# A change to a kernel

A Trainium2 kernel in Tile. Each change is traced through the code before it is run; then its result is given, and at the end why.

## The inputs

From the reference program:

~~~python
D_MODEL = 1024
BATCH = 1
SEQ = 512
DEPTH = 1
D_MIX = D_MODEL
MLA_HEADS = 4
MLA_NOPE = 128
MLA_ROPE = 64
MLA_QK = MLA_NOPE + MLA_ROPE
MLA_V = 128
MLA_Q_LORA = 384
MLA_KV_LORA = 256
DIFF_HEADS = 4
DIFF_DQK = 64
DIFF_DV = 2 * DIFF_DQK
IN_MLA = MLA_Q_LORA + MLA_KV_LORA + MLA_ROPE
IN_DIFF_Q = DIFF_HEADS * 2 * DIFF_DQK
IN_DIFF_V = DIFF_HEADS * DIFF_DV
IN_COLS = IN_MLA + 2 * IN_DIFF_Q + IN_DIFF_V
ROPE_THETA = 10000.0
Q_BLOCK = 128
RMS_EPS = 1e-6
PEER_HEADS = 8
PEER_NKEYS = 128
PEER_EXPERTS = PEER_NKEYS * PEER_NKEYS
PEER_DK_HALF = 128
PEER_TOPK = 16
PEER_CHUNK = 128
ADA_INIT = 0.2
DEPTH_2 = 2
N_A_LAYERS = DEPTH_2 // 2
N_B_LAYERS = DEPTH_2 - N_A_LAYERS
EPS = 1e-6
EXPAND = 2
CONV_D = EXPAND * D_MODEL
CONV_WIDTH = 3
N_HEADS = 16
HEAD_DIM = D_MODEL // N_HEADS
N_KV_GROUPS = 4
HEADS_PER_GROUP = N_HEADS // N_KV_GROUPS
ATTN_D = N_HEADS * HEAD_DIM
KV_D = N_KV_GROUPS * HEAD_DIM
N_BRANCH = 3
N_KV_STREAMS = 6
ROT_DIM = HEAD_DIM // 4
CMP_BLOCK = 32
def setup_inputs(seed=0):
    out = dict(first_inputs(seed))
    for name, value in second_inputs(seed + 1).items():
        if name != "x":
            out[name + "_2"] = value
    return out
def setup_inputs(seed=0):
    import zlib
    import numpy as np
    out = dict(_drawn_inputs(seed))
    spreads = {}
    factors = {'norm1_g': 8.0,
     'mla_q_lat_g': 8.0,
     'mla_w_q_up': 3.76,
     'mla_kv_lat_g': 8.0,
     'mla_q_g': 8.0,
     'mla_k_g': 8.0,
     'diff_q_g': 8.0,
     'diff_k_g': 8.0,
     'diff_lq1': 62.761,
     'diff_lk1': 6.235,
     'diff_lq2': 5.731,
     'diff_lk2': 2.947,
     'diff_subln_g': 8.0,
     'norm2_g': 8.0,
     'a_norm_2': 5.342,
     'kv_norm_2': 64.0,
     'cmp_pos_k_2': 58.207,
     'cmp_pos_v_2': 30.624,
     'b_norm_2': 64.0,
     'final_norm_2': 29.814}
    for name, (base, spread) in spreads.items():
        noise = np.random.default_rng([zlib.crc32(name.encode()), seed]).standard_normal(out[name].shape)
        drawn = base * np.exp(spread * noise) if base else spread * noise
        out[name] = __import__('jax').numpy.asarray(drawn.astype(out[name].dtype))
    for name, factor in factors.items():
        out[name] = (out[name] * factor).astype(out[name].dtype)
    return out
~~~

## The kernel

This version passes the check below. Parts that the changes do not touch are left out, as marked.

~~~python
import math
from contextlib import ExitStack
import numpy as np
import concourse.bass as bass
import concourse.tile as tile
from concourse import mybir
from concourse._compat import with_exitstack
F32 = mybir.dt.float32
F32R = mybir.dt.float32r
BF = mybir.dt.bfloat16
I32 = mybir.dt.int32
U32 = mybir.dt.uint32
AF = mybir.ActivationFunctionType
OP = mybir.AluOpType
AX = mybir.AxisListType
PSUM = bass.MemoryType.PSUM
DRAM = bass.MemoryType.DRAM
P = 128
S = 512
NT = S // P
D = 1024
KD = D // P
EPS = 1e-6
# ... lines 24 to 33 stand in the diff
QA = (0, 1, 2, 3)
QB = (3, 0, 2, 1)
GRP_V = list(range(32 - NGA, 32)) + list(range(32 - NGA))
QZ = [(k, m) for k in ("b_q", "b_z") for m in range(KD)]
# ... lines 38 to 40 left out
ALL = slice(0, S)
HALVES = (slice(0, HALF), slice(HALF, S))
class Ctx:
    LOAD_AHEAD = 2
    SPLIT_AHEAD = 1
    def __init__(self, tc, a):
# ... lines 47 to 55 left out
        self.ge = self.act = self.norm = self.psp = None
        self.behind = []
        self.credit = self.credit2 = 0
    def add_unit(self, key, src, n):
        self.pos[key] = len(self.units)
        self.units.append((key, src, n))
    def _load(self, i):
        key, src, n = self.units[i]
        if self.vring is not None and key[0] == "V":
# ... lines 65 to 69 left out
        if len(src.shape) == 3:
            view = view.rearrange("p (a b) -> p a b", a=src.shape[1])
        self.load = self.nc.sync.dma_start(view, src)
        if self.load_after is not None:
            self.in_turn(self.load, self.load_after)
        self.raw[i] = t
    def _split(self, i):
        key, _, n = self.units[i]
        r = self.raw.pop(i)
        hi, lo = self.spare.pop(key, None) or [self.wpool.tile([P, 1024], F32R, name=n, bufs=3) for n in ("whi", "wlo")]
        self.first = first = self.nc.scalar.activation(hi[:, :n], r[:, :n], AF.Copy)
        self.last = self.nc.vector.tensor_tensor(lo[:, :n], r[:, :n], hi[:, :n].bitcast(F32), op=OP.subtract)
        if self.behind:
            for op, prev in zip((first, self.last), self.behind.pop(0)):
                if prev is not None:
                    self.in_turn(op, prev)
        self.hl[i] = (hi, lo)
    def ahead(self, key):
        i = self.pos[key]
        while self.loaded < len(self.units):
            ahead = VB - 1 if self.vring is not None and self.units[self.loaded][0][0] == "V" else self.LOAD_AHEAD + 1
# ... lines 91 to 94 left out
        while self.split < min(i + self.SPLIT_AHEAD + 1, len(self.units)):
# ... lines 96 to 98 left out
    def get(self, key, pump=3.0):
        i = self.ahead(key)
        self.pump(pump)
        self.pump2(self.rate2)
        return self.hl.pop(i)
    def later(self, gen):
        self.bg.append(gen)
    def pump(self, n):
        self.credit = self._work(self.bg, self.credit + n)
    def in_turn(self, op, prev=None):
        self.tc.add_manual_dep(op.ins, (prev or self.last).ins.name,
                               mybir.DependencyInfo(mybir.DependencyClass.NoSync, mybir.DependencyReason.DATA),
                               reason="pace")
    def later2(self, gen):
        self.bg2.append(gen)
    def pump2(self, n):
        self.credit2 = self._work(self.bg2, self.credit2 + n)
    def _work(self, gens, n):
        while n > 0 and gens:
            try:
                n -= next(gens[0]) or 0
            except StopIteration:
                gens.pop(0)
        return min(n, 0)
    def drain2(self):
        while self.bg2:
            self.credit2 = self._work(self.bg2, 1.0)
    def new_x(self):
        self.xscope = ExitStack()
        pool = self.xscope.enter_context(self.tc.tile_pool(name="xr", bufs=1, side="right"))
        self.ctx.push(self.xscope)
        return pool.tile([P, KD, S], F32, name="xres")
    def drain_to(self, n):
        while len(self.bg) > n:
            self.credit = self._work(self.bg, 1.0)
    def drain(self):
        while self.bg:
            self.credit = self._work(self.bg, 1.0)
# ... lines 137 to 142 left out
    def gemm_w(self, key, out, act, k0=0, start=True, stop=True, pump=3.0):
        hi, lo = self.get(key, pump)
        for k in range(KD):
            c = slice(k * P, (k + 1) * P)
            self.mm3(out, (hi[:, c], lo[:, c]), (act[0][:, k0 + k, :], act[1][:, k0 + k, :]),
                     start and k == 0, stop and k == KD - 1)
    def gemm_halves(self, jobs, act, done=None, after=None):
        ahead, self.SPLIT_AHEAD = self.SPLIT_AHEAD, 0
        jobs = [(o, [(self.get(key), k0) for key, k0 in us]) for o, us in jobs]
        self.products = []
        self.SPLIT_AHEAD = ahead
        for ts in HALVES:
            for j, (o, us) in enumerate(jobs):
                for i, ((hi, lo), k0) in enumerate(us):
                    for k in range(KD):
                        cc = slice(k * P, (k + 1) * P)
                        self.mm3(o[:, ts], (hi[:, cc], lo[:, cc]), (act[0][:, k0 + k, ts], act[1][:, k0 + k, ts]),
                                 i == 0 and k == 0, i == len(us) - 1 and k == KD - 1)
                        self.products.append(self.product)
# ... lines 162 to 179 left out
        self.nc.scalar.activation(out, ssq, AF.Sqrt, bias=self.eps, scale=1.0 / n)
# ... lines 181 to 190 left out
    def add(self, acc, w, k):
        s = self.cs[:, k:k + 1]
        if k == 0:
            return self.c.nc.vector.tensor_scalar(acc, w, s, None, op0=OP.mult)
        return self.c.nc.vector.scalar_tensor_tensor(acc, w, s, acc, op0=OP.mult, op1=OP.add)
    def later(self, j, room, ps, behind=None):
# ... lines 197 to 211 left out
    return bass.AP(tensor=ap.tensor, offset=ap.offset, ap=[[0, n]] + list(ap.ap))
def load_consts(c):
    nc, a = c.nc, c.a
    cp = c.cpool
    c.ident = cp.tile([P, P], F32, name="ident")
# ... lines 217 to 235 left out
class Norm:
    def __init__(self, c, psp, x):
        self.c, self.x = c, x
        self.bank = lambda: psp.tile([P, S], F32, name="ps")
        self.scope = ExitStack()
        c.ctx.push(self.scope)
        self.pool = self.scope.enter_context(c.tc.tile_pool(name="norm", bufs=1, side="right"))
        self.acc = self.pool.tile([P, S], F32, name="acc")
        self.r = self.pool.tile([P, S], F32, name="r")
        self.rows = slice(0, P)
# ... lines 246 to 289 left out
        self.rows = slice(0, 1)
        nc.scalar.activation(self.acc[0:1, :], row[0:1, :], AF.Copy)
        return self.finish(ALL)
    def scale(self, k, ts, g, sh, act):
# ... lines 294 to 306 left out
        self.c.last = nc.vector.scalar_tensor_tensor(act[1][:, k, :], x, g[:, k:k + 1], hi.bitcast(F32), op0=OP.mult,
                                                     op1=OP.subtract)
# ... lines 309 to 318 left out
def phase_a(c, xres, mod):
    tc, nc, a = c.tc, c.nc, c.a
    with tc.tile_pool(name="pa", bufs=1) as pool, ExitStack() as scope, ExitStack() as pscope:
        psp = pscope.enter_context(tc.tile_pool(name="psa", bufs=7, space=PSUM))
# ... lines 323 to 332 left out
        norm = Norm(c, psp, xres).whole()
        first = held["vM"].rearrange("p (h j) n -> p h j n", h=2)
        two = [pool.tile([P, NT, 768], F32, name="raw", bufs=2).rearrange("p t n -> p (t n)") for _ in range(2)]
        ring = [t[:, i * D:(i + 1) * D] for i in range(3) for t in two]
# ... lines 337 to 341 left out
        for hf in range(2):
            for k in range(KD):
                w = ring[(hf * KD + k) % len(ring)].rearrange("p (j n) -> p j n", j=2)
                src = a["ada_w"][k * P:(k + 1) * P, 0:2 * D].rearrange("p (j n) -> p j n", j=2)
# ... lines 346 to 435 left out
        def transposes(src, nblk, put):
            for b0 in range(0, nblk, 4):
                n = min(4, nblk - b0)
                pt = psp.tile([P, S], F32, name="ps") if psx is None else psx.tile([P, S], F32, name="s", bufs=SA)
# ... lines 440 to 444 left out
        def lat(name, raw, N, g, nb):
# ... lines 446 to 461 left out
            def src(i):
# ... lines 463 to 471 left out
        def heads64(raw, ssq, rs, G, n0=0):
            junk = pool.tile([P, 768], F32, name="nsq", bufs=2)
            for tb in range(NT):
                nc.scalar.activation(junk[:, :G * 64], raw[:, tb, n0:n0 + G * 64], AF.Square)
                nc.vector.tensor_reduce(ssq[:, tb, :], junk[:, :G * 64].rearrange("p (g d) -> p g d", g=G),
                                        axis=AX.X, op=OP.add)
# ... lines 478 to 480 left out
        def rot_heads(raw, rs, G, tab, n0=0, dst=None):
# ... lines 482 to 486 left out
        def diff_qk(name, raw, tab):
# ... lines 488 to 491 left out
            dst = held["qT" if name == "dq" else "kT"]
# ... lines 493 to 552 left out
        def kpe():
            ssq = pool.tile([P, NT, 1], F32, name="ssqp")
            rs = pool.tile([P, NT, 1], F32, name="rsp")
            yield from heads64(raw_kv, ssq, rs, 1, 256)
            yield 1.5
            kp2 = pool1.tile([P, NT, 2, 64], F32, name="kp2")
            yield from rot_heads(raw_kv, rs, 1, rt_mk, 256, lambda tb: [kp2[:, tb, i:i + 1, :] for i in range(2)])
            transposes(lambda i: kp2[:, i, :, :].rearrange("p a b -> p (a b)"), NT,
                       lambda b0, n, pt: nc.scalar.activation(kpeT, pt, AF.Copy))
            yield 1.5
# ... lines 563 to 583 left out
        for i in range(2):
            nc.vector.scalar_tensor_tensor(junk, lqk[:, 2 * i, :], 1.0, lqk[:, 2 * i + 1, :], op0=OP.mult,
                                           op1=OP.mult, accum_out=lam[:, i:i + 1])
# ... lines 587 to 589 left out
        scope.close()
        def bg(step):
            c.pump(A1)
        pool2 = scope.enter_context(tc.tile_pool(name="pa2", bufs=1))
        mixed = (pool.tile([P, KD, S], F32R, name="act_hi"), pool.tile([P, KD, S], F32R, name="act_lo"))
        c.drain2()
        pscope.close()
        psx = pscope.enter_context(tc.tile_pool(name="psat", bufs=1, space=PSUM))
        od = pool2.tile([P, NT, 4, P], F32, name="od")
# ... lines 599 to 604 stand in the diff
            ss = [psx.tile([P, S], F32, name="s", bufs=SA)[:, :n] for _ in range(2)]
            for i in range(2):
                r_ = slice(i * 64, i * 64 + 64)
                nc.tensor.matmul(ss[i], dT["dq"][r_, h, qb * P:n], dT["dk"][r_, h, :n], start=True, stop=False)
# ... lines 609 to 611 left out
        def d_p(j, ss):
            n = (jobs[j][1] + 1) * P
            mx = pool2.tile([P, 2], F32, name="amx", bufs=4)
            sm = pool2.tile([P, 2], F32, name="asm", bufs=4)
            rs = pool2.tile([P, 2], F32, name="ars", bufs=8)
            p1, p2 = [pool2.tile([P, S], F32, name="aP", bufs=4)[:, :n] for _ in range(2)]
            for p, s_, i in ((p1, ss[0], 0), (p2, ss[1], 1)):
                nc.vector.tensor_reduce(mx[:, i:i + 1], s_, axis=AX.X, op=OP.max, negate=True)
                nc.scalar.activation(p, s_, AF.Exp, bias=mx[:, i:i + 1], scale=1.0, accum_out=sm[:, i:i + 1])
# ... lines 621 to 625 left out
        def d_t(j, p):
            n = (jobs[j][1] + 1) * P
            pt = psx.tile([P, S], F32, name="pt", bufs=PA)
            for b in range(n // P):
                nc.tensor.transpose(pt[:, b * P:(b + 1) * P], p[:, b * P:(b + 1) * P], c.ident)
            w = pool2.tile([P, S], F32, name="aT", bufs=3)
            nc.scalar.activation(w[:, :n], pt[:, :n], AF.Copy)
# ... lines 633 to 637 left out
        def d_o(j, w):
# ... lines 639 to 642 left out
            nc.scalar.activation(od[:, qb, h, :], o, AF.Copy, scale=r1_of[j])
            jk = pool2.tile([P, P], F32, name="oj", bufs=2)
            nc.scalar.activation(jk, od[:, qb, h, :], AF.Square, accum_out=ssqo[:, qb * 4 + h:qb * 4 + h + 1])
# ... lines 646 to 648 left out
        for h in range(4):
            transposes(lambda i: raw_mq[:, i, h * 192:h * 192 + 128], NT,
                       lambda b0, n, pt: nc.scalar.activation(qT[:, h, :], pt, AF.Copy))
            transposes(lambda i: raw_mk[:, i, h * P:(h + 1) * P], NT,
                       lambda b0, n, pt: nc.vector.tensor_copy(kT[:, h, :], pt))
        qpT = pool2.tile([P, 2, S], F32, name="qpT")
# ... lines 655 to 696 left out
        psp = pscope.enter_context(tc.tile_pool(name="psao", bufs=8, space=PSUM))
        spool = scope.enter_context(tc.tile_pool(name="spare", bufs=1))
        c.norm = norm = Norm(c, psp, xres)
        def add(m, o, ts):
            nc.vector.scalar_tensor_tensor(xres[:, m, ts], o[:, ts], mod[:, 16 + m:17 + m], xres[:, m, ts], op0=OP.mult,
                                           op1=OP.add)
            norm.square(m, ts, m == 0)
# ... lines 704 to 714 left out
        c.gemm_halves([(outs[m], [(("w_out", m), 0)]) for m in range(AL, KD)], mixed, lambda j, o, ts: add(AL + j, o, ts),
                      lambda ts: norm.finish(ts) if ts == HALVES[0] else None)
# ... lines 717 to 736 left out
class Act:
    def __init__(self, c):
        scope = ExitStack()
        c.ctx.push(scope)
        self.pool = scope.enter_context(c.tc.tile_pool(name="act", bufs=1))
    def two(self, dtype=F32R):
        return tuple(self.pool.tile([P, KD, S], dtype, name="act", bufs=2) for _ in range(2))
class Banks:
    NAMES = ("s", "s", "s", "s", "pt", "pt", "o", "z")
    def __init__(self, pool):
        self.pool, self.i = pool, 0
    def tile(self, shape, dtype, name="ps", bufs=None):
        if name == "ps":
            name = self.NAMES[self.i % len(self.NAMES)]
            self.i += 1
        return self.pool.tile(shape, dtype, name=name, bufs=self.NAMES.count(name))
def open_psum(c):
    c.pscope = ExitStack()
    c.ctx.push(c.pscope)
    c.psp = Banks(c.pscope.enter_context(c.tc.tile_pool(name="psc", bufs=1, space=PSUM)))
    return c.psp
CAND = [(0, 1, 16, 0), (1, 2, 8, 16), (2, 3, 5, 24), (3, 4, 4, 29), (4, 5, 3, 33), (5, 8, 2, 36), (8, 16, 1, 42)]
NCAND = 50
LOWEST = -3.0e38
def phase_peer(c, xres, xscope, mod):
# ... lines 762 to 781 stand in the diff
        yG = gpool.tile([P, D], F32, name="yG")
# ... lines 783 to 790 stand in the diff
        def done(j, o, ts):
            if ts == HALVES[0] and j == 0:
                norm.finish(HALVES[1], c.products[FJ])
            if ts == HALVES[0] and j == NF - 1:
                scale(HALVES[1])
        scale(HALVES[0])
        c.behind = [norm.marks[0]] * 3
        first = [psp.tile([P, S], F32, name="mm", bufs=3) for _ in range(NF)]
        c.gemm_halves([(o, [(("peer_q", hp), 0)]) for hp, o in enumerate(first)], act, done)
        applied = norm.marks[-1][1]
# ... lines 801 to 812 stand in the diff
            nc.vector.match_replace(tmp, vals[:, 0:8], src, LOWEST)
            nc.vector.max(vals[:, 8:16], tmp)
            nc.vector.max_index(idx[:, 8:16], vals[:, 8:16], tmp)
        def keys16(hp, s_):
            for tb in (3, 0, 1, 2):
                tmp = pool.tile([P, P], F32, name="stmp", bufs=2)
                top16(sv[:, tb, hp // 2, hp % 2, :], si[:, tb, hp // 2, hp % 2, :], s_[:, tb * P:(tb + 1) * P], tmp)
                yield 1.3
        def select(tb):
# ... lines 822 to 824 left out
            nc.vector.tensor_scalar(i1s, fi[:, :, 0, :], float(P), None, op0=OP.mult)
            cand = pool.tile([P, 8, NCAND], F32, name="cand", bufs=1)
            cidx = pool.tile([P, 8, NCAND], F32, name="cidx", bufs=1)
            yield 0.4
            for dst, A, B in ((cand, sv[:, tb, :, 0, :], sv[:, tb, :, 1, :]), (cidx, i1s, fi[:, :, 1, :])):
                for a0, a1, nb, o in CAND:
                    na = a1 - a0
                    if na == 1:
                        nc.vector.tensor_tensor(dst[:, :, o:o + nb], A[:, :, a0:a1].to_broadcast([P, 8, nb]),
                                                B[:, :, 0:nb], op=OP.add)
                    elif nb == 1:
                        nc.vector.tensor_tensor(dst[:, :, o:o + na], A[:, :, a0:a1],
                                                B[:, :, 0:1].to_broadcast([P, 8, na]), op=OP.add)
                    else:
                        for a_ in range(a0, a1):
                            oo = o + (a_ - a0) * nb
                            nc.vector.tensor_tensor(dst[:, :, oo:oo + nb], A[:, :, a_:a_ + 1].to_broadcast([P, 8, nb]),
                                                    B[:, :, 0:nb], op=OP.add)
                yield 1.2
            fv = pool.tile([P, 8, 16], F32, name="fv", bufs=1)
            fp = pool.tile([P, 8, 16], U32, name="fp", bufs=1)
            for h in range(8):
                tmp = pool.tile([P, P], F32, name="stmp", bufs=2)
                top16(fv[:, h, :], fp[:, h, :], cand[:, h, :], tmp[:, :NCAND])
                if h % 2:
# ... lines 850 to 856 stand in the diff
            sm = pool.tile([P, 8], F32, name="gss", bufs=1)
            nc.vector.tensor_reduce(sm, g, axis=AX.X, op=OP.add)
            nc.vector.reciprocal(sm, sm)
# ... lines 860 to 865 stand in the diff
                nc.vector.tensor_tensor(hot, fpf[:, h, :, None].to_broadcast([P, 16, NCAND]),
                                        iob[:, None, :].to_broadcast([P, 16, NCAND]), op=OP.is_equal)
# ... lines 868 to 955 stand in the diff
                for tb in range(NT):
                    nc.tensor.matmul(sp[:, tb * P:(tb + 1) * P], qT[:, tb * P:(tb + 1) * P], skT[:, hp, :], start=True,
                                     stop=True)
                s_ = pool.tile([P, S], F32, name="s_", bufs=2)
                nc.scalar.activation(s_, sp, AF.Copy)
                c.later(keys16(hp, s_))
            return f
        def rows_of_h():
            for hf in range(2):
                pt = psp.tile([P, S], F32, name="tp", bufs=1)
                for k in range(4):
                    kk = 4 * hf + k
                    hs = pool.tile([P, P], F32, name="stmp", bufs=2)
                    nc.vector.tensor_tensor(hs, act[0][:, kk, ND:S].bitcast(F32), act[1][:, kk, ND:S].bitcast(F32),
                                            op=OP.add)
# ... lines 971 to 977 stand in the diff
        c.later(c.ada.later(5, lambda: yG, g2ps, applied))
        for hp in range(16):
            if hp < NF:
# ... lines 981 to 984 left out
            qT = pool.tile([P, S], F32, name="qT", bufs=2)
            nc.scalar.activation(qT, o, AF.Copy)
            if pend:
# ... lines 988 to 994 stand in the diff
        for grp in range(32):
            ga = gpool.tile([P, 4, ND], F32, name="ga", bufs=NGA)
            for j in range(4):
# ... lines 998 to 1003 stand in the diff
                nc.gpsimd.dma_start(Ad[grp], ga.rearrange("p j t -> p (j t)"))
# ... lines 1005 to 1011 stand in the diff
        c.vring = [t.rearrange("p k t -> p (k t)")[:, i * 1024:(i + 1) * 1024] for t in c.act.two(F32) for i in range(4)]
        vpool = vscope.enter_context(tc.tile_pool(name="pv", bufs=1))
# ... lines 1014 to 1027 stand in the diff
                grps[grp] = ga
            gates_of[grp] = gg
        def weight(i):
            g, j = divmod(i, 4)
            if j == 0:
                for grp in order[g:g + 2]:
                    if grp not in gates_of:
# ... lines 1035 to 1045 stand in the diff
            wq[i] = (hi, lo)
        weight(0)
        for i in range(P):
            if i + 1 < P:
                weight(i + 1)
            if i >= 112 and i % 2 == 0:
                k = (i - 112) // 2
                c.in_turn(nc.sync.dma_start(xres2[:, k, :], xd[:, k, :]), c.load)
            c.pump2(GV)
            if i < P - 1:
                ws = [(i, *c.get(("V", i), 0), wq.pop(i))]
# ... lines 1057 to 1059 left out
            else:
                c.drain2()
                ahead, c.SPLIT_AHEAD = c.SPLIT_AHEAD, 0
                ws = held + [(i, *c.get(("V", i), 0), wq.pop(i))]
                c.SPLIT_AHEAD = ahead
            for m in (3, 4, 5, 6, 7, 0, 1, 2) if i < P - 1 else range(KD):
                cc = slice(m * P, (m + 1) * P)
                for e, hi, lo, w in ws:
                    c.mm3(y[m][:, 0:ND], (hi[:, cc], lo[:, cc]), w, e == 0, e == P - 1)
                if i == P - 1:
                    nc.tensor.transpose(y[m][:, ND:S], yG[:, m * P:(m + 1) * P], c.ident)
                    nc.vector.scalar_tensor_tensor(xres2[:, m, :], y[m], mod[:, 40 + m:41 + m], xres2[:, m, :],
                                                   op0=OP.mult, op1=OP.add)
        c.vring = None
# ... lines 1074 to 1080 stand in the diff
        c.add_unit(("U", e), c.a["peer_u"][e], 1024)
    for i in range(P):
        c.add_unit(("V", i), v[:, 4 * GRP_V[i // 4] + i % 4, :], 1024)
def phase_conv(c, xres):
    tc, nc, a = c.tc, c.nc, c.a
    act = c.cact = c.act.two()
    psp = c.psp
    with tc.tile_pool(name="cv", bufs=1) as pool:
# ... lines 1089 to 1094 left out
        norm = Norm(c, psp, xres)
        for k in range(KD):
            norm.bare(k, c.gain["a_norm"], act)
        c.behind = [norm.marks[i] if i is not None else (None, None) for i in CH]
        r2 = norm.pool.tile([P, S], F32, name="r2")
# ... lines 1100 to 1103 left out
        def half2(j, t, z):
            sz = pool.tile([P, S], F32, name="sz", bufs=2)
            nc.vector.tensor_tensor(sz, z, norm.r, op=OP.mult)
# ... lines 1107 to 1109 left out
        for j in range(16):
            cc = block(1, j)
            u = block(2, j)
            if j == 0:
                for k in range(KD):
                    norm.square(k, ALL, k == 0, c.first)
                b = block(0, j)
                norm.finish(ALL)
                nc.vector.tensor_tensor(r2, norm.r, norm.r, op=OP.mult)
# ... lines 1119 to 1126 left out
            nc.vector.tensor_tensor(t, t, norm.r, op=OP.mult)
# ... lines 1128 to 1132 left out
        norm.scope.close()
        c.norm = norm = Norm(c, psp, xres)
# ... lines 1135 to 1148 left out
def phase_nsa(c, xres, xscope, out):
    tc, nc, a = c.tc, c.nc, c.a
    SCALE = 64.0 ** -0.5
    with ExitStack() as nscope, ExitStack() as scope0, ExitStack() as scope:
# ... lines 1153 to 1161 left out
        gates = pool.tile([P, NT, 48], F32, name="gates")
# ... lines 1163 to 1172 left out
        psp = c.psp
        p1 = scope.enter_context(tc.tile_pool(name="ns1", bufs=1))
        kscope = ExitStack()
        pk = kscope.enter_context(tc.tile_pool(name="nsk", bufs=1))
        norm, act = c.norm, c.cact
# ... lines 1178 to 1201 left out
        def rope_d(o, scale, r=None):
# ... lines 1203 to 1224 left out
        def hidden(kv):
# ... lines 1226 to 1244 left out
            bias = p1.tile([P, 2], F32, name="cbias", bufs=2)
# ... lines 1246 to 1275 left out
        o1 = gemm(("w_kv", 2, 1))
# ... lines 1277 to 1281 left out
        o1 = gemm(("w_kv", 3, 1))
# ... lines 1283 to 1289 left out
        for tb in range(NT):
# ... lines 1291 to 1310 left out
        def put_q(m, o):
# ... lines 1312 to 1322 left out
            ev = e.rearrange("p (t h) n -> p t (h n)", h=2)
# ... lines 1324 to 1333 left out
            gv = gates.rearrange("p t (h b) -> p t h b", b=3)[:, :, 2 * m:2 * m + 2, 0]
# ... lines 1335 to 1338 left out
        def turn_c(m, e):
            pt = psp.tile([P, S], F32, name="ps")
# ... lines 1341 to 1370 left out
        with tc.tile_pool(name="nsx", bufs=1) as p1:
# ... lines 1372 to 1374 left out
        p1 = scope.enter_context(tc.tile_pool(name="ns3", bufs=1))
# ... lines 1376 to 1378 left out
        norm = Norm(c, psp, xres)
        def add(m, o, ts):
            nc.vector.tensor_tensor(xres[:, m, ts], o[:, ts], xres[:, m, ts], op=OP.add)
            norm.square(m, ts, m == 0)
# ... lines 1383 to 1398 left out
def attend(c, pool, psp, Q, Khi, Klo, V, vbd, pcT, gates, sz, gate):
# ... lines 1400 to 1407 left out
    def f_s(j, st):
        m, qb, i = jobs[j]
        h, g, n = 2 * m + i, m // 2, (qb + 1) * P
        ss, one = both(psp, "s", n)
# ... lines 1412 to 1417 left out
    def f_p(j, st):
        m, qb, i = jobs[j]
        h, n = 2 * m + i, (qb + 1) * P
        ss, one = st
# ... lines 1422 to 1436 left out
    def f_t(j, p):
        m, qb, i = jobs[j]
        n = (qb + 1) * P
        pts, one = both(psp, "pt", n)
# ... lines 1441 to 1444 left out
        for dst, src in zip(ws, pts) if one is None else [(w1, one)]:
            nc.scalar.activation(dst, src, AF.Copy)
        return ws
    def f_o(j, ws):
# ... lines 1449 to 1454 left out
        if i == 0:
            rr = slice(64 * (m % 2), 64 * (m % 2) + 64)
            nc.tensor.matmul(o[:, t], vbd[rr, g, :], pcT[rr, g, t], start=True, stop=False, skip_group_check=True)
        rr = slice(64 * i, 64 * i + 64)
# ... lines 1459 to 1468 left out
    credit = 0
    def step_z():
# ... lines 1471 to 1475 left out
        steps = gate(todo.pop(0), psp.tile([P, S], F32, name="z"), pool)
        next(steps)
        return True
    def bg(step):
        nonlocal credit
        credit += ZR
        while credit >= 1 and step_z():
            credit -= 1
# ... lines 1484 to 1498 left out
def tile_kernel(ctx, tc, a, out):
    c = Ctx(tc, a)
    c.ctx = ctx
    c.cpool = ctx.enter_context(tc.tile_pool(name="consts", bufs=1))
    c.wpool = ctx.enter_context(tc.tile_pool(name="weights", bufs=1))
    load_consts(c)
# ... lines 1505 to 1510 stand in the diff
    xres = phase_peer(c, xres, c.xscope, mod)
    phase_conv(c, xres)
    phase_nsa(c, xres, c.xscope, out)
def _layout(i):
    f = {}
    n = lambda x: np.ascontiguousarray(x)
# ... lines 1517 to 1529 left out
    f["kv_up"] = n(i["mla_w_kv_up"][0].reshape(2, P, 4, 2, P).transpose(3, 1, 0, 2, 4)).reshape(2, P, 1024)
    f["w_out"] = stat(i["w_out"][0])
    f["gains"] = n(np.stack([cols(i[k].reshape(-1)) for k in ("norm2_g", "a_norm_2", "kv_norm_2", "b_norm_2",
                                                              "final_norm_2")], 1))
# ... lines 1534 to 1541 stand in the diff
    kv = i["w_kv_2"].reshape(D, 6, 256)
    f["w_kv"] = stat(n(kv[:, [0, 1, 2, 4]].reshape(D, 1024)))
    f["w_kv_v"] = n(kv[:, [3, 5]].reshape(D, 512))
    f["cmp_w1"] = n(np.stack([i["cmp_w1_k_2"], i["cmp_w1_v_2"]]))
    f["cmp_w2"] = n(np.stack([np.concatenate([i["cmp_w2_k_2"]] * 2, 1), np.concatenate([i["cmp_w2_v_2"]] * 2, 1)]))
    f["cmp_pos"] = n(np.stack([cols(i["cmp_pos_k_2"].reshape(-1)), cols(i["cmp_pos_v_2"].reshape(-1))]))
    b = i["b_w_in_2"][0]
    f["b_q"] = stat(n(b[:, :1024]))
    f["b_gate"] = stat(n(np.pad(b[:, 1024:1072], ((0, 0), (0, 80)))))[0]
    f["b_z"] = stat(n(b[:, 1072:]))
    f["b_out"] = stat(i["b_w_out_2"][0])
# ... lines 1553 to 1559 stand in the diff
    inv2 = (np.float32(500000.0) ** (-np.arange(0, 16, 2, dtype=np.float32) / np.float32(16))).astype(np.float32)
    ang2 = (np.arange(S, dtype=np.float32)[:, None] * inv2[None, :]).astype(np.float32)
    cs, sn = np.cos(ang2).T.astype(np.float32), np.sin(ang2).T.astype(np.float32)
    r16 = np.zeros((P, 2, S), np.float32)
    r16[:, 0] = 1.0
    sw = np.zeros((P, P), np.float32)
# ... lines 1566 to 1571 left out
    t_ = np.arange(S).reshape(NT, P).T[:, :, None]
    n_ = np.arange(64)[None, None, :] % 32
    f["cmask"] = ((16 * n_ + 31 <= t_) & (n_ < 31)).astype(np.float32)
    f["rope64"] = np.ascontiguousarray(t.reshape(NT, P, 64).transpose(1, 0, 2))
    return f
OUT_SHAPE = (KD, P, S)
def kernel(**inputs):
    import concourse.bacc as _bacc
    from concourse.bass_utils import run_bass_kernel_spmd as _run
    nc = _bacc.Bacc("TRN2", target_bir_lowering=False, num_devices=1)
    arrays, aps = {}, {}
    laid = _layout({k: np.asarray(v) for k, v in inputs.items()})
    laid.update(_constants())
    for name, v in laid.items():
        arrays[f"in_{name}_dram"] = v
        aps[name] = nc.dram_tensor(f"in_{name}_dram", v.shape, mybir.dt.from_np(v.dtype), kind="ExternalInput").ap()
# ... lines 1588 to 1592 left out
    return np.ascontiguousarray(got.reshape(D, S).T)[None]
~~~

## The check

Each version is built for the chip and then run in the instruction-level simulator with its race detector on. The run must end, and the outputs must be finite and agree with the reference within bounds. A version can fail by a data race, a semaphore race, a deadlock, NaN or inf, wrong values, a read of memory that it has not written, or a refusal by the build. The simulator fills memory that was never written with NaN and refuses most reads of bytes that still belong to an earlier tile. Tile gives a tile its slot at its first write; tiles of one tag take their slots in the order in which the code first writes them, while other ready work may be reordered; a deadlock over slots is found when the kernel is built.

## Change 1, to the kernel above

~~~diff
--- before.py
+++ after.py
@@ -24,10 +24,20 @@
 NEG = -1e30
 ND = 384
 A1, A2, A4, A5, A6 = 1.5, 3.0, 1.2, 2.0, 1.2
-GU, BU, GUL, BUL, GV = 1.6, 2.4, 1.6, 2.4, 1.6
+GU = 1.6
+BU = 2.4
+GUL = 1.6
+BUL = 2.4
+GV = 1.6
 ZR = 1.0
+ZN = 256
+ZS = 4
 SA, PA, OA = 4, 2, 2
-VB, GB, NGA, W1, FO = 8, 3, 2, 4, 8
+VB, GB, W1, FO = 8, 3, 4, 8
+NGA = 4
+UV = 3
+SEL = (0, 3, 1, 2)
+SC = 3.0
 AL, NL, NF, FJ = 4, 3, 3, 1
 SP0, SP1 = 4, 2
 CH = (None, 3, 5)
@@ -599,6 +609,14 @@
         ssqo = pool.tile([P, NT * 4], F32, name="ssqo")
         jobs = [(h, qb) for h in range(4) for qb in QA]
         O = {}
+        zero = pool2.tile([P, ZN], F32, name="zero")
+        nc.vector.memset(zero, 0.0)
+        for g in c.G:
+            g = g.rearrange("(p i) t -> p (i t)", p=P)
+            n = P * P // ZS
+            for i in range(ZS):
+                nc.gpsimd.dma_start(g[:, i * n:(i + 1) * n].rearrange("p (r n) -> p r n", n=ZN),
+                                    zero[:, None, :].to_broadcast([P, n // ZN, ZN]))
         def d_s(j, st):
             h, qb = jobs[j]
             n = (qb + 1) * P
@@ -762,20 +780,17 @@
     tc, nc, a = c.tc, c.nc, c.a
     stack = ExitStack()
     dram = stack.enter_context(tc.tile_pool(name="spill", bufs=1, space=DRAM))
-    NC_ = ND // 32
-    Gd = dram.tile([NC_, P, P * 32], F32, name="Gd")
     Ad = [dram.tile([P, 4 * ND], F32, name=f"Ad{g}") for g in range(32)]
     xd = dram.tile([P, KD, S], F32, name="xd")
     nc.gpsimd.dma_start(xd, xres)
     act = c.act.two()
     gpool = stack.enter_context(tc.tile_pool(name="pg", bufs=1))
-    with ExitStack() as gscope, ExitStack() as psc, ExitStack() as vscope, ExitStack() as hscope, \
-            ExitStack() as sscope, ExitStack() as rscope:
-        gcpool = gscope.enter_context(tc.tile_pool(name="pgc", bufs=1))
+    with ExitStack() as psc, ExitStack() as vscope, ExitStack() as hscope, \
+            ExitStack() as sscope:
         pool = hscope.enter_context(tc.tile_pool(name="pe", bufs=1))
         psp = psc.enter_context(tc.tile_pool(name="pse", bufs=1, space=PSUM))
-        iof = pool.tile([P, P], F32, name="iof")
-        nc.scalar.dma_start(iof, a["iota128"])
+        iof = pool.tile([P, NCAND + 1], F32, name="iof")
+        nc.scalar.dma_start(iof, a["iota"])
         iob = pool.tile([P, NCAND], BF, name="iob")
         nc.vector.tensor_copy(iob, iof[:, 0:NCAND])
         hG = gpool.tile([P, D], F32, name="hG")
@@ -783,8 +798,9 @@
         eiG = gpool.tile([P, P], I32, name="eiG")
         gG = gpool.tile([P, P], F32, name="gG")
         aG = gpool.tile([P, P], F32, name="aG")
+        wG = gpool.tile([P, P], F32, name="wG")
         ge, norm = c.ge, c.norm
-        norm.bank = lambda: psp.tile([P, S], F32, name="gp", bufs=2)
+        norm.bank = lambda: psp.tile([P, S], F32, name="np", bufs=2)
         def scale(ts):
             for k in range(KD):
                 norm.scale(k, ts, ge, mod[:, 24:32], act)
@@ -801,12 +817,10 @@
         norm.scope.close()
         xscope.close()
         pool = sscope.enter_context(tc.tile_pool(name="pe1", bufs=1))
-        rpool = rscope.enter_context(tc.tile_pool(name="pr", bufs=1, side="right"))
         skT = pool.tile([P, 16, P], F32, name="skT")
         nc.scalar.dma_start(skT, a["sub_keys"])
         sv = pool.tile([P, NT, 8, 2, 16], F32, name="sv")
         si = pool.tile([P, NT, 8, 2, 16], U32, name="si")
-        idxT = rpool.tile([P, 3, ND], F32, name="idxT")
         def top16(vals, idx, src, tmp):
             nc.vector.max(vals[:, 0:8], src)
             nc.vector.max_index(idx[:, 0:8], vals[:, 0:8], src)
@@ -850,7 +864,7 @@
                     yield 1.6
             fpf = pool.tile([P, 8, 16], BF, name="fpf", bufs=1)
             nc.vector.tensor_copy(fpf, fp)
-            g = pool.tile([P, 8, 16], F32, name="gsm", bufs=1)
+            g = pool.tile([P, 8, 16], F32, name="gsm", bufs=4)
             nc.vector.tensor_tensor(g, fv, fv[:, :, 0:1].to_broadcast([P, 8, 16]), op=OP.subtract)
             nc.scalar.activation(g, g, AF.Exp)
             yield 0.5
@@ -860,6 +874,8 @@
             nc.vector.tensor_tensor(g, g, sm[:, :, None].to_broadcast([P, 8, 16]), op=OP.mult)
             yield 0.6
             e = pool.tile([P, 8, 16], F32, name="eidx", bufs=1)
+            dense = tb * P < ND
+            at = pool.tile([P, 8, 16], I32, name="at", bufs=3) if dense else eiG.rearrange("p (h j) -> p h j", h=8)
             for h in range(8):
                 hot = pool.tile([P, 16, NCAND], BF, name="dechot", bufs=1)
                 oh = pool.tile([P, 16, NCAND], F32, name="decoh", bufs=1)
@@ -868,88 +884,57 @@
                 nc.vector.tensor_tensor(oh, hot, cidx[:, h, None, :].to_broadcast([P, 16, NCAND]), op=OP.mult)
                 yield 1.8
                 nc.vector.tensor_reduce(e[:, h, :], oh, axis=AX.X, op=OP.add)
+                if dense:
+                    nc.vector.tensor_scalar(at[:, h, :], e[:, h, :], float(P), iof[:, NCAND:], op0=OP.mult, op1=OP.add)
+                    scatters.append((tb, g, at, h))
                 yield 0.9
-            gv = g.rearrange("p h j -> p (h j)")
-            ev = e.rearrange("p h j -> p (h j)")
-            if tb * P >= ND:
-                nc.vector.tensor_copy(eiG, ev)
-                nc.vector.tensor_copy(gG, gv)
+            sel_left.discard(tb)
+            if not dense:
+                nc.vector.tensor_copy(eiG, e.rearrange("p h j -> p (h j)"))
+                nc.vector.tensor_copy(gG, g.rearrange("p h j -> p (h j)"))
                 yield 0.4
                 c.later2(gather())
-                return
-            ei = pool.tile([P, 2, P], I32, name="ei", bufs=1)
-            nc.vector.tensor_copy(ei[:, 0, :], ev)
-            nc.vector.tensor_scalar(ei[:, 1, :], ei[:, 0, :], 127, None, op0=OP.bitwise_and)
-            nc.vector.tensor_scalar(ei[:, 0, :], ei[:, 0, :], 7, None, op0=OP.logical_shift_right)
-            i12 = pool.tile([P, 2, P], F32, name="i12", bufs=1)
-            nc.vector.tensor_scalar(i12[:, 1, :], ei[:, 1, :], -1.0, None, op0=OP.mult)
-            nc.vector.tensor_copy(i12[:, 0, :], ei[:, 0, :])
-            yield 1.0
-            pt = psp.tile([P, S], F32, name="tp", bufs=1)
-            for i, src in enumerate((i12[:, 0, :], i12[:, 1, :], gv)):
-                nc.tensor.transpose(pt[:, i * P:(i + 1) * P], src, c.ident)
-            nc.scalar.activation(idxT[:, :, tb * P:(tb + 1) * P], pt[:, :3 * P].rearrange("p (i t) -> p i t", i=3), AF.Copy)
-            sel_left.discard(tb)
-            yield 0.0
-            yield from gates(tb)
-        near = {}
-        def gates(tb):
-            def flush(hots, gc, q):
-                gp = psp.tile([P, 4, P], F32, name="gp", bufs=2)
-                for j, (o1, o2) in enumerate(hots):
-                    nc.tensor.matmul(gp[:, j, :], o1, o2, start=True, stop=True)
-                dst = gc[:, :, q * 4:q * 4 + 4]
-                nc.scalar.activation(dst, gp.rearrange("p t i -> p i t"), AF.Copy)
-            for ch in range(4):
-                gc = gcpool.tile([P, P, 32], F32, name="gc", bufs=2)
-                near[tb * 4 + ch] = gc
-                prev = None
-                for q in range(8):
-                    hots = []
-                    for j in range(4):
-                        t = tb * P + ch * 32 + q * 4 + j
-                        o1 = rpool.tile([P, P], F32, name="oh1", bufs=6)
-                        o2 = rpool.tile([P, P], F32, name="oh2", bufs=6)
-                        nc.vector.tensor_scalar(o1, iof, idxT[:, 0, t:t + 1], idxT[:, 2, t:t + 1], op0=OP.is_equal,
-                                                op1=OP.mult)
-                        if j < 3:
-                            d_ = rpool.tile([P, P], F32, name="ohd", bufs=2)
-                            nc.scalar.activation(d_, iof, AF.Abs, bias=idxT[:, 1, t:t + 1])
-                            nc.scalar.activation(o2, d_, AF.Relu, bias=1.0, scale=-1.0)
-                        else:
-                            nc.vector.tensor_scalar(o2, iof, idxT[:, 1, t:t + 1], 0.0, op0=OP.add, op1=OP.is_equal)
-                        hots.append((o1, o2))
-                    if prev is not None:
-                        flush(prev, gc, q - 1)
-                    prev = hots
+        scatters, one = [], []
+        def scatter(n):
+            scatter.credit = min(scatter.credit + n, 16.0)
+            while scatter.credit >= 1 and (one or scatters):
+                if not one:
+                    tb, g, at, h = scatters.pop(0)
+                    head = []
+                    one.extend((tb, g, at, h, j, head) for j in range(16))
+                tb, g, at, h, j, head = one.pop(0)
+                op = nc.gpsimd.indirect_dma_start(
+                    out=c.G[tb].rearrange("e t -> (e t)")[:, None],
+                    out_offset=bass.IndirectOffsetOnAxis(ap=at[:, h, j:j + 1], axis=0),
+                    in_=g[:, h, j:j + 1], in_offset=None, compute_op=OP.add)
+                for other in head:
+                    tc.declare_no_dep(op.ins, other.ins, reason="other experts of one head")
+                head.append(op)
+                scatter.credit -= 1
+        scatter.credit = 0.0
+        def gather():
+            def add(j, uv):
+                if j == 0:
+                    op = nc.vector.tensor_scalar(yG, uv[:, D:], wG[:, 0:1], None, op0=OP.mult)
+                else:
+                    op = nc.vector.scalar_tensor_tensor(yG, uv[:, D:], wG[:, j:j + 1], yG, op0=OP.mult, op1=OP.add)
+                c.in_turn(op)
+            last = None
+            for j in range(P):
+                uv = gpool.tile([P, 2 * D], F32, name="uv", bufs=UV)
+                nc.gpsimd.indirect_dma_start(out=uv, out_offset=None, in_=a["peer_uv"],
+                                             in_offset=bass.IndirectOffsetOnAxis(ap=eiG[:, j:j + 1], axis=0))
+                c.in_turn(nc.vector.scalar_tensor_tensor(uv[:, :D], uv[:, :D], 1.0, hG, op0=OP.mult, op1=OP.mult,
+                                                         accum_out=aG[:, j:j + 1]))
+                nc.scalar.activation(wG[:, j:j + 1], aG[:, j:j + 1], AF.Gelu)
+                nc.scalar.activation(wG[:, j:j + 1], wG[:, j:j + 1], AF.Copy, scale=gG[:, j:j + 1])
+                yield 1.2
+                if last is not None:
+                    add(j - 1, last)
                     yield 1.2
-                flush(prev, gc, 7)
-                if tb * 4 + ch < NC_ - 2:
-                    nc.gpsimd.dma_start(Gd[tb * 4 + ch], gc.rearrange("p i t -> p (i t)"))
-                yield 0.0
-        def gather():
-            def rows(tab, j, name, bufs):
-                t = gpool.tile([P, D], F32, name=name, bufs=bufs)
-                nc.gpsimd.indirect_dma_start(out=t, out_offset=None, in_=tab,
-                                             in_offset=bass.IndirectOffsetOnAxis(ap=eiG[:, j:j + 1], axis=0))
-                return t
-            for h in range(8):
-                sl = slice(16 * h, 16 * h + 16)
-                for j in range(16 * h, 16 * h + 16):
-                    u = rows(a["peer_u_rows"], j, "ug", 3)
-                    c.in_turn(nc.vector.scalar_tensor_tensor(u, u, 1.0, hG, op0=OP.mult, op1=OP.mult,
-                                                             accum_out=aG[:, j:j + 1]))
-                    yield 1.2
-                nc.scalar.activation(aG[:, sl], aG[:, sl], AF.Gelu)
-                nc.vector.tensor_tensor(gG[:, sl], gG[:, sl], aG[:, sl], op=OP.mult)
-                for j in range(16 * h, 16 * h + 16):
-                    v = rows(a["peer_v_rows"], j, "vg", 3)
-                    if j == 0:
-                        op = nc.vector.tensor_scalar(yG, v, gG[:, 0:1], None, op0=OP.mult)
-                    else:
-                        op = nc.vector.scalar_tensor_tensor(yG, v, gG[:, j:j + 1], yG, op0=OP.mult, op1=OP.add)
-                    c.in_turn(op)
-                    yield 1.2
+                last = uv
+            add(P - 1, last)
+            yield 1.2
         def scores(hp):
             def f(qT):
                 sp = psp.tile([P, S], F32, name="sc", bufs=1)
@@ -971,7 +956,7 @@
                     yield 0.2
                     nc.tensor.transpose(pt[:, k * P:(k + 1) * P], hs, c.ident)
                 nc.scalar.activation(hG[:, hf * S:(hf + 1) * S], pt, AF.Copy)
-        sel_left = set(range(ND // P))
+        sel_left = set(range(NT))
         pend = None
         g2ps = psp.tile([P, 8], F32, name="g2ps")
         c.later(rows_of_h())
@@ -988,7 +973,7 @@
                 pend[0](pend[1])
             pend = (scores(hp), qT)
         pend[0](pend[1])
-        for tb in (3, 0, 1, 2):
+        for tb in SEL:
             c.later(select(tb))
         dact = tuple(t[:, :, 0:ND] for t in act)
         grps, wq = {}, {}
@@ -998,6 +983,7 @@
                 o = psp.tile([P, S], F32, name="mm", bufs=3)
                 end = not sel_left
                 c.pump2(GUL if end else GU)
+                scatter(SC)
                 c.gemm_w(("U", grp * 4 + j), o[:, 0:ND], dact, pump=BUL if end else BU)
                 nc.scalar.activation(ga[:, j, :], o[:, 0:ND], AF.Gelu)
             if grp < 32 - NGA:
@@ -1005,7 +991,8 @@
             else:
                 grps[grp] = ga
         c.drain()
-        rscope.close()
+        while one or scatters:
+            scatter(16.0)
         sscope.close()
         hscope.close()
         psc.close()
@@ -1014,14 +1001,12 @@
         psp = open_psum(c)
         y = [psp.tile([P, S], F32, name="ps") for m in range(KD)]
         xres2 = c.new_x()
-        NF_ = NC_ - 2
-        F_ = NF_ * 32
         order = GRP_V
         gates_of = {}
         def load(grp):
-            gg = vpool.tile([P, NF_, 4, 32], F32, name="gg", bufs=GB)
-            nc.sync.dma_start(gg.rearrange("p c i t -> p c (i t)"),
-                              Gd[0:NF_, :, grp * P:(grp + 1) * P].rearrange("c p n -> p c n"))
+            gg = vpool.tile([P, ND // P, 4, P], F32, name="gg", bufs=GB)
+            for t, g in enumerate(c.G):
+                nc.sync.dma_start(gg[:, t], g.rearrange("(p i) t -> p i t", p=P)[:, 4 * grp:4 * grp + 4, :])
             if grp not in grps:
                 ga = gpool.tile([P, 4, ND], F32, name="ga", bufs=NGA)
                 nc.sync.dma_start(ga.rearrange("p j t -> p (j t)"), Ad[grp])
@@ -1035,11 +1020,8 @@
                         load(grp)
             gg, ga = gates_of[order[g]], grps[order[g]]
             w = vpool.tile([P, ND], F32, name="w", bufs=2)
-            nc.vector.tensor_tensor(w[:, :F_].rearrange("p (c t) -> p c t", c=NF_), gg[:, :, j, :],
-                                    ga[:, j, :F_].rearrange("p (c t) -> p c t", c=NF_), op=OP.mult)
-            for n in range(NF_, NC_):
-                t = slice(n * 32, n * 32 + 32)
-                nc.vector.tensor_tensor(w[:, t], near[n][:, order[g] * 4 + j, :], ga[:, j, t], op=OP.mult)
+            nc.vector.tensor_tensor(w.rearrange("p (c t) -> p c t", t=P), gg[:, :, j, :],
+                                    ga[:, j, :].rearrange("p (c t) -> p c t", t=P), op=OP.mult)
             hi = vpool.tile([P, ND], F32R, name="w_hi", bufs=3)
             lo = vpool.tile([P, ND], F32R, name="w_lo", bufs=3)
             c.halves(hi, lo, w)
@@ -1074,7 +1056,7 @@
     stack.close()
     return xres2
 def units_peer(c):
-    v = c.a["peer_v_rows"].rearrange("(i j) d -> i j d", j=P)
+    v = c.a["peer_uv"][:, D:].rearrange("(i j) d -> i j d", j=P)
     for hp in range(16):
         c.add_unit(("peer_q", hp), c.a["peer_q"][hp], 1024)
     for e in range(P):
@@ -1505,6 +1487,8 @@
     xres = c.new_x()
     mod = c.cpool.tile([P, 48], F32, name="mod")
     c.act = Act(c)
+    c.dram = ctx.enter_context(tc.tile_pool(name="gates", bufs=1, space=DRAM))
+    c.G = [c.dram.tile([P * P, P], F32, name=f"G{t}") for t in range(ND // P)]
     for units in (units_a, units_peer, units_conv, units_nsa):
         units(c)
     phase_a(c, xres, mod)
@@ -1534,8 +1518,7 @@
     f["peer_q"] = stat(i["peer_w_q"][0])
     f["sub_keys"] = n(i["peer_sub_keys"][0].reshape(16, P, P).transpose(2, 0, 1))
     f["peer_u"] = n(i["peer_u"][0].reshape(P, P, KD, P).transpose(1, 3, 2, 0)).reshape(P, P, D)
-    f["peer_u_rows"] = n(i["peer_u"][0])
-    f["peer_v_rows"] = n(i["peer_v"][0])
+    f["peer_uv"] = n(np.concatenate([i["peer_u"][0], i["peer_v"][0]], 1))
     f["a_conv"] = n(i["a_conv_w_2"][0].reshape(3, 16, P).transpose(2, 0, 1))
     f["a_in"] = stat(i["a_w_in_2"][0])
     f["a_out"] = stat(i["a_w_out_2"][0])
@@ -1553,7 +1536,8 @@
     return f
 def _constants():
     f = {"ident": np.eye(P, dtype=np.float32)}
-    f["iota128"] = np.ascontiguousarray(np.broadcast_to(np.arange(P, dtype=np.float32), (P, P)))
+    f["iota"] = np.concatenate([np.tile(np.arange(NCAND, dtype=np.float32), (P, 1)),
+                                np.arange(P, dtype=np.float32)[:, None]], 1)
     inv = (1.0 / (np.float32(10000.0) ** (np.arange(32, dtype=np.float32) / np.float32(32)))).astype(np.float32)
     ang = (np.arange(S, dtype=np.float32)[:, None] * inv[None, :]).astype(np.float32)
     t = np.concatenate([np.cos(ang), np.sin(ang)], axis=1).astype(np.float32)
~~~

### Trace

1. The hunks, in order.
- Constants: `ZN = 256`, `ZS = 4`, `NGA` 2 → 4, `UV = 3`, `SEL = (0, 3, 1, 2)`, `SC = 3.0`.
- `phase_a`: SBUF tile `zero` [128, 256] f32; GpSimd DMAs clear each `c.G`.
- `phase_peer` head: `Gd`, `pgc`, `pr`, `idxT` removed; `iof` is [128, 51]; `wG` added; PSUM tag `gp` renamed `np`.
- `select`: `gsm` bufs 1 → 4; new `at` [128, 8, 16] I32, bufs 3; jobs appended to `scatters`.
- `gates` replaced by `scatter` (accumulating indirect DMA into `c.G[tb]`, with `declare_no_dep`); `gather` reads fused rows into `uv` [128, 2048], bufs 3.
- U loop: `scatter(SC)` per expert block; leftovers flushed after `c.drain()`.
- V loop: `gg` [128, 3, 4, 128] loaded from `c.G`; one multiply per `weight`.
- `c.G`: three DRAM tiles [16384, 128]; `peer_uv`; `iota` of 51 columns.

2. Zero fill. `g` is viewed as [128, 16384]; `n = 16384 // 4 = 4096`; i = 0 covers columns 0..4095, i = 3 covers 12288..16383. Each destination is [128, 16, 256], each source `zero` repeated 16 times. The Trainium skill, DMA: Bandwidth & Descriptors, allows a repeating source and forbids only a repeating destination; this destination names each element once. One DMA has 128 × 16 = 2048 runs of 1 KiB, 128 per engine. All 3 × 8 MiB are written, after `nc.vector.memset(zero, 0.0)`, in a phase traced before any scatter.

3. Scatter index. `at[:, h, :] = e * 128 + iof[:, 50]`, and column 50 holds `np.arange(P)`, the partition p. Token 0 with e = 0 gives 0; token 127 with e = 16383 gives 2097151, the last of 16384 × 128 = 2097152 elements. All values lie below 2^24, so the fp32 arithmetic is exact. `iof` lives in pool `pe`, closed by `hscope.close()` after the flush. The pointer scalar is [128, 1] f32 in SBUF at partition 0.

4. Can one DMA repeat an index? Its 128 indices differ mod 128, one per partition, so each is unique. Both sides are f32 and the issuer is GpSimd, the queue that accumulation requires.

5. Can two unordered scatters hit one element? `declare_no_dep` links only ops within one `head` list. For a token, the 16 picks of a head come from distinct candidate positions; `CAND` lists distinct pairs (a, b): 16 + 8 + 5 + 4 + 3 + 6 + 8 = 50 = `NCAND`. Distinct pairs give distinct experts so long as the top-16 indices are distinct; an exact tie among f32 scores is the one gap. Different tokens differ mod 128. So the 16 DMAs touch disjoint bytes. How the race detector sizes the footprint of an indirect write is not printed, and the Trainium skill does not say; this stays an open risk.

6. Across heads the same expert can recur for a token. `head = []` is fresh per head, so op j = 0 of head h+1 keeps its dependence on the earlier writers of `c.G[tb]`. Op j = 1 of head h+1 is freed only from j = 0 of its own list; no line removes its edge to ops of head h or to the zero fill. Whether the tracker still holds all 16 ops of head h as writers, and not just the last, is a property of the builder that the printed lines leave open. The same question applies to the read in `load`. Second open risk, possible and not shown.

7. Are `at` and `g` written before each scatter is traced? `scatters.append` follows the `tensor_scalar` into `at[:, h, :]`; `g` is finished before the loop over h. Yes on both. Counts: 3 dense blocks × 8 heads × 16 = 384 scatters; the U loop offers 128 × 3 = 384 credits, capped at 16 while idle; `while one or scatters` issues the remainder before `sscope.close()`.

8. Slots of the held tiles. `gsm` is allocated once per `select`, 4 times, with 4 slots; `at` only when `dense` (tb 0, 1, 2), 3 times, with 3 slots. Neither tag reuses a slot, so late scatters hold up no later tile of these two tags. `eidx` (bufs 1) is read only by VectorE ops inside its own `select`. For tb = 3, `at` is an unused view of `eiG`.

9. `gather` by hand. j = 0: `uv` slot A, product into `aG[:, 0]`, Gelu into `wG[:, 0]`, scaled by `gG[:, 0]`. j = 1: slot B, then `add(0, A)` overwrites `yG`. j = 2: slot C, `add(1, B)`. j = 3 needs A, whose last reader `add(0)` is already traced. j = 127 is followed by `add(126)` and `add(127)`. Two tiles are live at most, of three. The product overwrites `uv[:, :D]` only; `add` reads `uv[:, D:]`, the v row. `eiG` and `gG` are copied before `c.later2(gather())`. `yG` also serves `c.ada.later(5, ...)` as room; that generator stands ahead of every `select` in the same first-in list, so it ends first. `c.in_turn` points at `c.last`, an earlier instruction, so its edges run backwards and form no cycle.

10. Layout of the gates. `(p i) t`: row e = 128p + i, so partition p is the first key and i the second, as in the removed `gc`. `gg[:, t]` is [128, 4, 128] = G[128p + 4·grp + j, token]. For U block 4·grp + j, `peer_u` puts expert 128·i1 + (4·grp + j) on partition i1, and the V unit reads `v[:, 4 * GRP_V[i // 4] + i % 4, :]`, the same row. `w` viewed [128, 3, 128] puts token 128c + t against `gg[:, c, j, t]`. The three agree. The V source has row pitch 2048 and contiguous 1024 elements.

11. `NGA = 4`. Groups 28..31 stay resident in four slots; `GRP_V` starts 28, 29, 30, 31, 0. At g = 0 `load` takes 28 and 29; g = 1 adds 30; g = 2 adds 31; g = 3 adds group 0, whose `ga` needs the slot of 28, read last by `weight(3)`, traced long before. `gg` with `GB = 3`: the fourth tile (31) comes at g = 2, after the readers of 28.

12. Space per partition. Removed: `gc` 32 KiB, `ug` and `vg` 24 KiB, `idxT` 4.5 KiB, one-hots 7 KiB. Added: `uv` 24 KiB, `ga` +12 KiB, `gg` 3 × (6 − 5) KiB, under 5 KiB of small tiles. The phase shrinks. `zero` adds 1 KiB to `pa2`, whose total cannot be formed from the printed lines. PSUM in `pse`: np 2, mm 3, sc 1, tp 1, g2ps 1 = 8 banks of 8.

13. Removed waits. `gates` ordered its own tiles, `idxT`, `gp` and `Gd`; `near` has no remaining reader.

14. Weighing. No fault certain on every schedule was found. Possible, in order: a build refusal over `pa2` space or the scatter's form, then a race report on `c.G` from steps 5 and 6. The riskiest access is the unordered accumulate into `c.G[tb]`; the line `at = e * 128 + iof[:, NCAND:]` makes its targets disjoint, and `head = []` keeps heads apart. The forecast is a pass, with a data race the likeliest alternative.

Verdict before the run: it passes the check (chance of passing: 60 in 100).

### Result

The version failed with a data race.

~~~text
RaceCondition: Single-core race (core 0)
READ(G1_85) without proper synchronization with prior op WRITE(G1_85) that updates DMASW0_49 to 400, but this READ only waited on DMASW0_49 >= 384. Both are SDMA packets (numbered per (queue, engine) ring, over the whole run, in the order their producers registered them): prior is packet #192 on SWDGE queue 0 (qPoolDynamic) engine 8; current is packet #197 on SWDGE queue 0 (qPoolDynamic) engine 8: same ring (engine 8), but no packet from #192 up to (not including) #197 carries DMB, and a bit on the later packet itself orders nothing before it. Remedy: DMB on the earlier packet (or one between  [cut]
Prior Instruction I-7729 :  PL DMACopy wait:S[DMASW0_49]>=384 out=[dt.float32@G1_85_set:[[1, 2097152], [1, 1]]] in=[dt.float32@gsm_6478_set+29:[[128, 128], [1, 1]], dt.int32@at_6486_set+29:[[128, 128], [1, 1]], R[Pool_last_index_7727]] queue=qPoolDynamic mode=Copy oob_is_err=True cce_op=AluOpType.add single_packet=False ant_dge_precooked=False  update:S[DMASW0_49]+=16
Current Instruction I-7785 :  PL DMACopy wait:S[DMASW5_49]>=384 out=[dt.float32@G1_85_set:[[1, 2097152], [1, 1]]] in=[dt.float32@gsm_6478_set+34:[[128, 128], [1, 1]], dt.int32@at_6486_set+34:[[128, 128], [1, 1]], R[Pool_last_index_7783]] queue=qPoolDynamic mode=Copy oob_is_err=True cce_op=AluOpType.add single_packet=False ant_dge_precooked=False  update:S[DMASW5_49]+=16
~~~

## Trying a fix

Step 6's open risk: +29 (I-7729) is head 1, j = 13; +34 (I-7785) is head 2, j = 2. Nothing between them waits for DMASW0_49 at 400. `declare_no_dep` drops edges that a last-writer history likely needs. A repair must chain every scatter, which also covers `load`.

~~~diff
--- before.py
+++ after.py
@@ -901,14 +901,10 @@
                 if not one:
                     tb, g, at, h = scatters.pop(0)
-                    head = []
-                    one.extend((tb, g, at, h, j, head) for j in range(16))
-                tb, g, at, h, j, head = one.pop(0)
-                op = nc.gpsimd.indirect_dma_start(
+                    one.extend((tb, g, at, h, j) for j in range(16))
+                tb, g, at, h, j = one.pop(0)
+                nc.gpsimd.indirect_dma_start(
                     out=c.G[tb].rearrange("e t -> (e t)")[:, None],
                     out_offset=bass.IndirectOffsetOnAxis(ap=at[:, h, j:j + 1], axis=0),
                     in_=g[:, h, j:j + 1], in_offset=None, compute_op=OP.add)
-                for other in head:
-                    tc.declare_no_dep(op.ins, other.ins, reason="other experts of one head")
-                head.append(op)
                 scatter.credit -= 1
         scatter.credit = 0.0
~~~

Each scatter writes the same declared range of `c.G[tb]`, so without the exemption each waits for the full completion of the one before it. The last scatter then stands for all 128 of its tensor when `load` reads. No tile, slot or byte is added, and every new edge points backwards, so no deadlock should arise. The remaining risk is another fault behind this one, in the later `gather` or the gate loads, which this run did not reach. Chance of passing: 83 in 100.

The patched version passed the check.

The patched version passed, though it was not run on a chip. The pass confirms that edges between successive scatters remove the race; it does not show how the builder keeps its history of writers. The patch cures the fault but orders more than needed: it gives up the overlap of the 16 picks of one head, whose targets are disjoint by step 5 unless scores tie exactly. So "must chain every scatter" in the try is too strong: of the other scatters, each pick needs to wait only for the picks of earlier heads on the same tensor. The read in `load` rests on the same chain and was not tested alone. The try's words "which this run did not reach" are not shown for `gather`: with `SEL = (0, 3, 1, 2)` it is queued at the end of `select(3)`, before `select(1)` supplies the scatters into G1 that the message names.

## Why change 1 failed

The deciding rule is in the Trainium skill, DMA: Bandwidth & Descriptors. An accumulating DMA reads its destination and writes it later, a write landing in between is lost, and a shared ring does not order a later read behind an earlier write. On a chip a gate term could be lost where one token chooses one expert in two heads and the two accumulates are in flight together.

Before the change no printed DMA accumulated: `gates` built each block in its own `gc` tile, and a plain DMA stored all but the last two blocks, each into its own slice, `Gd[tb * 4 + ch]`.

The trace in hindsight. Step 6 reached the place, then filed it as "possible and not shown", resting on "no line removes its edge to ops of head h or to the zero fill". It left open whether such edges exist for every pick; no printed line creates them, and the message shows one missing. Step 14 is false in "`head = []` keeps heads apart": a fresh list only limits which edges are removed and adds no wait. Its claim of disjoint targets holds within a head only, since step 6 itself says that an expert can recur across heads.

The printed `scatter` shows 16 picks freed from one another, followed directly by 16 more on the same `c.G[tb]`, with no explicit wait on the whole earlier set. That should have outweighed the pass.

For the second suspicion of step 6, the read in `load`, the patched version adds no wait of its own; with the scatters in one chain, a wait on the last of them suffices. In the patched version the footprint question of step 5 decides nothing, since the picks are not exempted. The count of scatters in step 7 and the index range in step 3 hold.

To carry over. When `declare_no_dep` frees a group of accumulating DMAs from one another, check that every later accumulate or read that can touch the same bytes is ordered behind the completion of each member of the group, directly or through a chain of waits. Find what makes that order; a shared queue or an assumed automatic edge is not enough once edges inside the group have been removed.
